# A change to a kernel

A Trainium2 kernel in raw Bass. Each change is traced through the code before it is run; then its result is given, and at the end why.

## The inputs

From the reference program:

~~~python
D_MODEL = 1024
BATCH = 1
SEQ = 256
DEPTH = 1
CHUNK = 64
DN_HEADS = 8
DN_HEAD_DIM = 64
DN_WIDTH = DN_HEADS * DN_HEAD_DIM
CONV_WIDTH = 4
POOL_GROUPS = 4
POOL_WINDOWS = (2, 4, 8, 16)
POOL_WIDTH = D_MODEL // 2
POOL_GROUP_DIM = POOL_WIDTH // POOL_GROUPS
N_BRANCH = 2
IN_WIDTH = 3 * DN_WIDTH + DN_WIDTH + 2 * DN_HEADS + POOL_WIDTH + N_BRANCH * D_MODEL
N_EXPERTS = 32
TOP_K = 4
D_FF = D_MODEL
SWIGLU_LIMIT = 7.0
SWIGLU_ALPHA = 1.702
NORM_EPS = 1e-6
kernel_name = "hybrid_deltanet_pool_moe_block"
_drawn_inputs = setup_inputs
def setup_inputs(seed: int = 0) -> dict:
    key = jax.random.key(seed)
    ks = jax.random.split(key, 24)
    f32 = jnp.float32
    nrm = lambda k, shape, s: jax.random.normal(k, shape, f32) * s
    dt = jnp.exp(jax.random.uniform(ks[4], (DEPTH, DN_HEADS), f32,
                                    math.log(1e-3), math.log(1e-1)))
    return {
        "x": jax.random.normal(ks[0], (BATCH, SEQ, D_MODEL), f32),
        "g_mix": 1.0 + nrm(ks[1], (DEPTH, D_MODEL), 0.02),
        "w_in": nrm(ks[2], (DEPTH, D_MODEL, IN_WIDTH), D_MODEL ** -0.5),
        "conv_w": nrm(ks[3], (DEPTH, CONV_WIDTH, 3 * DN_WIDTH), CONV_WIDTH ** -0.5),
        "a_log": jnp.log(jax.random.uniform(ks[5], (DEPTH, DN_HEADS), f32, 1.0, 16.0)),
        "dt_bias": dt + jnp.log(-jnp.expm1(-dt)),
        "dn_norm": 1.0 + nrm(ks[6], (DEPTH, DN_HEAD_DIM), 0.02),
        "w_up_a": nrm(ks[7], (DEPTH, DN_WIDTH, D_MODEL), DN_WIDTH ** -0.5),
        "pool_w": nrm(ks[8], (DEPTH, POOL_GROUPS, POOL_GROUP_DIM, POOL_GROUP_DIM), POOL_GROUP_DIM ** -0.5),
        "pool_scale": 1.0 + nrm(ks[9], (DEPTH, POOL_WIDTH), 0.02),
        "w_up_b": nrm(ks[10], (DEPTH, POOL_WIDTH, D_MODEL), POOL_WIDTH ** -0.5),
        "w_out": nrm(ks[11], (DEPTH, D_MODEL, D_MODEL), D_MODEL ** -0.5),
        "g_ffn": 1.0 + nrm(ks[12], (DEPTH, D_MODEL), 0.02),
        "w_router": nrm(ks[13], (DEPTH, D_MODEL, N_EXPERTS), D_MODEL ** -0.5),
        "b_router": nrm(ks[14], (DEPTH, N_EXPERTS), 0.01),
        "w_gate_up": nrm(ks[15], (DEPTH, N_EXPERTS, D_MODEL, 2 * D_FF), D_MODEL ** -0.5),
        "b_gate_up": nrm(ks[16], (DEPTH, N_EXPERTS, 2 * D_FF), 0.01),
        "w_down": nrm(ks[17], (DEPTH, N_EXPERTS, D_FF, D_MODEL), D_FF ** -0.5),
        "b_down": nrm(ks[18], (DEPTH, N_EXPERTS, D_MODEL), 0.01),
        "g_final": 1.0 + nrm(ks[19], (D_MODEL,), 0.02),
    }
def setup_inputs(seed=0):
    import zlib
    import numpy as np
    out = dict(_drawn_inputs(seed))
    spreads = {}
    factors = {'dn_norm': 2.827,
     'b_gate_up': 8.0,
     'b_down': 24.017,
     'g_final': 23.0,
     'pool_scale': 3.717,
     'b_router': 3.071}
    for name, (base, spread) in spreads.items():
        noise = np.random.default_rng([zlib.crc32(name.encode()), seed]).standard_normal(out[name].shape)
        drawn = base * np.exp(spread * noise) if base else spread * noise
        out[name] = __import__('jax').numpy.asarray(drawn.astype(out[name].dtype))
    for name, factor in factors.items():
        out[name] = (out[name] * factor).astype(out[name].dtype)
    return out
~~~

## The kernel

This version passes the check below. Parts that the changes do not touch are left out, as marked.

~~~python
from contextlib import ExitStack
import concourse.bass as bass
import numpy as np
from concourse import mybir
F32 = mybir.dt.float32
I32 = mybir.dt.int32
ALU = mybir.AluOpType
ACT = mybir.ActivationFunctionType
AX = mybir.AxisListType
P = 128
D = 1024
L = 256
TT = L // P
KD = D // P
HEADS, HD = 8, 64
HP = HEADS // 2
C = 64
NCH = L // C
SLOTS = HP * NCH
HALF = SLOTS // 2
DN = HEADS * HD
TAPS = 4
POOLS = (2, 4, 8, 16)
UPAD = 16
E = 32
# ... lines 26 to 28 left out
EPS = 1e-6
# ... lines 30 to 32 left out
GU_UNITS = KD
WD_UNITS = F // P // 2
LEVELS = (2, 4, 8, 16, 32)
# ... lines 36 to 42 stand in the diff
PARAMS, _at = {}, 0
for _n, _w in (("conv", 12 * TAPS), ("dn", 1), ("pscale", 4), ("alog", HEADS), ("dtb", HEADS),
# ... lines 45 to 49 left out
def const_table():
# ... lines 51 to 66 left out
    put("upper", e >= c)
    put("m1", (c % 2 == 1) & (e == c - 1))
# ... lines 69 to 74 stand in the diff
K0, Q0, V0, Z0, BA0, U0, GA0 = DN, 0, 2 * DN, 3 * DN, 4 * DN, 4 * DN + 16, 4 * DN + 16 + D // 2
GB0 = GA0 + D
# ... lines 77 to 85 stand in the diff
    n = WUSE.index((kind, i))
    dve = kind in W_ON_DVE
    return n, sum((k in W_ON_DVE) == dve for k, _ in WUSE[:n + 1])
JOBS = ([(n, h) for n in ("KT", "VT", "KK", "KQ", "AT") for h in (0, 1)]
# ... lines 90 to 93 left out
        + [(n, h) for n in ("WT", "U") for h in (0, 1)]
        + [("O", 0), ("DS", 0), ("WS", 1), ("O", 1), ("DS", 1), ("WS", 2), ("O", 2), ("DS", 2),
# ... lines 96 to 112 stand in the diff
    jobs(("KQ", 0), ("KQ", 1), ("AT", 0), ("AT", 1))
    filler(2)
# ... lines 115 to 123 left out
    for n in range(NCH):
# ... lines 125 to 128 left out
        if n < NCH - 1:
            jobs(("DS", n))
            filler()
# ... lines 132 to 139 stand in the diff
def on_act(job):
    return job[0][0:2] in ("KT", "VT", "AT", "TN", "NT", "WT", "U", "O")
def act_number(job):
    return sum(on_act(j) for j in JOBS[:JOB[job] + 1])
def build_program(nc, x, consts, params, w_in, pool_w, w_up_a, w_up_b, w_out, w_router,
                  w_gate_up, b_gate_up, w_down, b_down, g_final, out):
    with ExitStack() as ctx:
        def sb(name, shape, dt=F32):
            return ctx.enter_context(nc.sbuf_tensor(name, shape, dt))
        def sem(name):
            return ctx.enter_context(nc.semaphore(name))
        ps = ctx.enter_context(nc.psum_tensor("ps", [P, 8, 512], F32))
        ring = sb("ring", [P, GU_UNITS + WD_UNITS, UNIT])
        cst = sb("cst", [P, NCONST])
# ... lines 154 to 167 stand in the diff
        flag = sb("flag", [1, 2], I32)
        scr = ring[:, 0:GU_UNITS, :].rearrange("p u n -> p (u n)")
# ... lines 170 to 173 left out
        kT, qT, vT = cq[:, 0:4], cq[:, 4:8], cq[:, 8:12]
        o += 12 * L
        def slots(at):
            return scr[:, at:at + SLOTS * C].rearrange("p (s n) -> p s n", s=SLOTS)
        Kb, kd, vtok, F1, F2, A, qkT, egr = (slots(o + i * SLOTS * C) for i in range(8))
# ... lines 179 to 186 stand in the diff
        sg = zT[:, 0:2, :]
        zsig = F1.rearrange("p s n -> p (s n)").rearrange("p (b n) -> p b n", b=HP)
# ... lines 189 to 191 left out
        oT = kT
        S, Sg, vnew = state[:, 0], state[:, 1], state[:, 2]
        upa = ring[:, GU_UNITS:GU_UNITS + 2, :].rearrange("p u n -> p (u n)").rearrange(
            "p (k n) -> p k n", k=4)
# ... lines 196 to 202 stand in the diff
        selw = mo[:, 5888:6144].rearrange("p (t n) -> p t n", t=TT)
        sel = mo[:, 6144:6272].rearrange("p (t n) -> p t n", t=TT)
# ... lines 205 to 208 left out
        rt = mo[:, 7168:8192]
        h2T = hT
# ... lines 211 to 215 left out
        def cc(name):
            a, w = CONSTS[name]
            return cst[:, a:a + w]
        def pp(name):
# ... lines 220 to 225 stand in the diff
        av, ab, sp_, gtok, beta_t = (sm[:, 16 + 16 * i:32 + 16 * i].rearrange("p (t h) -> p t h", t=TT)
# ... lines 227 to 229 left out
        x_landed = [sem(f"x_landed{t}") for t in range(TT)]
        tables_landed = sem("tables_landed")
        small_landed = sem("small_landed")
        w_landed = [sem(f"w_landed{s}") for s in range(W_SLOTS)]
        upa_landed, upb_landed, wout_landed = sem("upa_landed"), sem("upb_landed"), sem("wout_landed")
# ... lines 235 to 237 left out
        ss_ready, var_sqrt, rstd_ready = sem("ss_ready"), sem("var_sqrt"), sem("rstd_ready")
        xn_ready, xT_done, hT_ready = sem("xn_ready"), sem("xT_done"), sem("hT_ready")
        w_done, w_act, w_dve = sem("w_done"), sem("w_act"), sem("w_dve")
        conv_ready, sig_ready, silu_ready = sem("conv_ready"), sem("sig_ready"), sem("silu_ready")
        sq_ready, sumsq_done, norm_sqrt, normed = (sem("sq_ready"), sem("sumsq_done"),
                                                   sem("norm_sqrt"), sem("normed"))
# ... lines 244 to 246 left out
        rows_done, rows_exp, rows_diff, f_exp, f_ready = (sem("rows_done"), sem("rows_exp"),
                                                          sem("rows_diff"), sem("f_exp"), sem("f_ready"))
        dn_pe, dn_dve, dn_act = sem("dn_pe"), sem("dn_dve"), sem("dn_act")
# ... lines 250 to 256 stand in the diff
            sem("soft_in"), sem("soft_exp"), sem("mask_ready"), sem("count_done"), sem("route_ready"))
# ... lines 258 to 261 left out
        gu_landed = [sem(f"gu_landed{u}") for u in range(GU_UNITS)]
# ... lines 263 to 278 left out
        def flat_banks(first, n):
            return ps[:, first:first + 2, :].rearrange("p b m -> p (b m)").rearrange(
                "p (s n) -> p s n", n=n)
# ... lines 282 to 287 left out
        def chunk(a, n):
            return a.rearrange("p (hp n) c -> p hp n c", hp=HP)[:, :, n, :]
# ... lines 290 to 321 stand in the diff
            def load_unit_wd(e, u):
# ... lines 323 to 325 left out
                        "a (k p) n -> p (a k) n", p=P)).then_inc(wd_landed[u], 16)
# ... lines 327 to 335 stand in the diff
            sp.wait_ge(w_done, wuse("ua", 3)[0] + 1)
            for u in range(WD_UNITS):
                load_unit_wd(0, u)
            def load_expert(i, e):
                sp.wait_ge(bias_used, i)
                load_bias(e)
                for k in range(GU_UNITS):
                    sp.wait_ge(gu_used, GU_UNITS * (i - 1) + k + 1)
# ... lines 344 to 361 left out
        def _(pe):
            def bank_free(kind, i):
                n = wuse(kind, i)[0]
                if n >= 2:
                    k2, i2 = WUSE[n - 2]
                    pe.wait_ge(w_dve if k2 in W_ON_DVE else w_act, wuse(k2, i2)[1])
                return n % 2
            def project(g, b):
                bank = bank_free("in", g)
                if b == 0:
# ... lines 372 to 378 stand in the diff
            def job(name, h):
# ... lines 380 to 384 left out
                if name in ("WS", "O", "DS"):
# ... lines 386 to 397 left out
                    for hp in range(HP):
                        for q in range(2):
                            r = slice(q * C, (q + 1) * C)
                            o_ = banks[q][:, hp * C:(hp + 1) * C]
# ... lines 402 to 405 left out
                            else:
                                if n:
                                    pe.matmul(o_, S[r, hp], chunk(egr, n)[r, hp], start=True, stop=False)
                                mm = pe.matmul(o_, vn[r, hp], chunk(qkT, n)[r, hp], start=n == 0, stop=True)
# ... lines 410 to 419 stand in the diff
                    pe.wait_ge(cols_ready, 1)
                if name == "KQ":
                    pe.wait_ge(normed, 2 * HP)
                if name == "AT":
                    after_job(pe, ("KK", h))
                if name[0] == "M":
                    pe.wait_ge(base_ready, 2 * (h + 1))
                    pe.wait_ge(lt_ready, 2 * LEVELS.index(int(level)) + h + 1)
# ... lines 428 to 436 left out
                for s in range(HALF):
                    sl = h * HALF + s
                    hp, n = sl // NCH, sl % NCH
# ... lines 440 to 464 left out
                project(g, 1)
# ... lines 466 to 476 stand in the diff
                for k in range(KD):
# ... lines 478 to 484 left out
            for t in range(TT):
                for r in range(2):
                    n = 2 * t + r
                    for q in range(2):
                        for i, (m, v) in enumerate(((tri, gtok), (ident, beta_t), (ones_blk, gtok))):
                            o_ = ps[q * C:(q + 1) * C, 6, 64 + 16 * i:80 + 16 * i].rearrange(
# ... lines 491 to 494 left out
            mm.then_inc(cols_done, 1)
# ... lines 496 to 501 stand in the diff
                    for q in range(2):
# ... lines 503 to 515 left out
            for what, *which in ORDER:
# ... lines 517 to 520 left out
                elif what == "pool":
# ... lines 522 to 527 left out
                    mm.then_inc(w_done, 1)
                elif what == "ub":
                    if which[0] == 0:
                        pe.wait_ge(upb_landed, 16)
                        pe.wait_ge(w_act, wuse("pool", 1)[1])
# ... lines 533 to 550 stand in the diff
                    pe.wait_ge(mix_ready, k // 2 + 1)
# ... lines 552 to 577 stand in the diff
                mm = pe.transpose(ps[0:E, 6, 128 + t * P:128 + (t + 1) * P], comb[:, t, 0:E], ident)
# ... lines 579 to 660 left out
        def _(dve):
            steps = [0]
            def step(ins):
                steps[0] += 1
                ins.then_inc(dve_step, 1)
                dve.wait_ge(dve_step, steps[0])
            def add_scaled(o_, a, s, b, o0=ALU.mult, o1=ALU.add):
# ... lines 668 to 682 stand in the diff
                    dve.wait_ge(xT_done, 2 * t + h + 1)
                    dve.tensor_tensor(
                        hT[:, 4 * h:4 * h + 4, t * P:(t + 1) * P],
                        ps[:, 2 + 2 * t + h, :].rearrange("p (k n) -> p k n", k=4),
                        bc(pp("gmix")[:, 4 * h:4 * h + 4], P), ALU.mult).then_inc(hT_ready, 1)
            conv = pp("conv").rearrange("p (b j) -> p b j", b=12)
            def convolve(g):
                dve.wait_ge(w_act, g + 1)
                if g == 0:
                    dve.wait_ge(pads_zeroed, 1)
                for b in (2 * g, 2 * g + 1):
                    step(dve.tensor_scalar(cq[:, b], cpad[:, b, 1:1 + L], conv[:, b, 0:1], None, ALU.mult))
                    for j in range(1, TAPS):
                        ins = add_scaled(cq[:, b], cpad[:, b, 1 + j:1 + j + L], conv[:, b, j:j + 1], cq[:, b])
                        if j < TAPS - 1:
                            step(ins)
                    ins.then_inc(conv_ready, 1)
            def silu(g):
# ... lines 701 to 712 stand in the diff
            step(dve.tensor_tensor(av, bav[:, :, HEADS:], rep(pp("dtb"), TT), ALU.add))
            add_scaled(ab, av, -1.0, av, ALU.mult, ALU.max).then_inc(ba_read, 1)
# ... lines 715 to 719 left out
            add_scaled(gtok, sp_, -1.0, rep(ea, TT), ALU.mult, ALU.mult).then_inc(g_ready, 1)
            dve.wait_ge(g_ready, 1)
            for t in range(TT):
                ins = dve.tensor_tensor(gtri[:, t], rep(tri, HEADS), bc(gtok[:, t], P), ALU.mult)
# ... lines 724 to 726 left out
            dve.tensor_copy(sm[:, 112:160], ps[:, 6, 64:112]).then_inc(cols_ready, 1)
# ... lines 728 to 730 left out
            convolve(3)
# ... lines 732 to 739 stand in the diff
                                   bc(colG, C), ALU.subtract))
            dve.tensor_scalar(F2, diff, 0.0, None, ALU.min).then_inc(rows_diff, 1)
            dve.tensor_scalar(F1, diff, 0.0, None, ALU.max).then_inc(rows_diff, 1)
# ... lines 743 to 752 stand in the diff
                kind = name.rstrip("0123456789")
                dve.wait_ge(dn_pe, JOB[(name, h)] + 1)
                if kind == "WT" and h == 0:
                    dve.wait_ge(lt_ready, 2 * len(LEVELS))
# ... lines 757 to 762 left out
                elif kind in ("WS", "DS"):
                    for q in range(2):
                        r = slice(q * C, (q + 1) * C)
                        v = banks[q][:, 0:HP * C].rearrange("p (s n) -> p s n", n=C)
                        if kind == "WS":
                            ins = dve.tensor_tensor(vnew[r], chunk(U, h)[r], v, ALU.subtract)
                        elif h == 0:
                            ins = dve.tensor_copy(S[r], v)
                        else:
                            ins = dve.tensor_tensor(S[r], Sg[r], v, ALU.add)
                    if kind == "DS":
                        ins.then_inc(s_ready, 1)
                        dve.wait_ge(s_ready, h + 1)
                        ins = dve.tensor_tensor(Sg, S, bc(egl.rearrange("p (hp n) -> p hp n", hp=HP)[
                            :, :, h + 1], C), ALU.mult)
                else:
                    for q in range(2):
# ... lines 780 to 784 left out
                        else:
                            ins = dve.tensor_tensor((A if kind == "KK" else qkT)[r, sl], v,
                                                    (F1 if kind == "KK" else F2)[r, sl], ALU.mult)
                ins.then_inc(dn_dve, 1)
            def gated(kind, i):
# ... lines 790 to 799 stand in the diff
            dve.wait_ge(f_ready, 2)
# ... lines 801 to 825 stand in the diff
                v = xs[:, t, c * 512:(c + 1) * 512]
# ... lines 827 to 846 stand in the diff
            top = rt[:, 192:208].rearrange("p (t e) -> p t e", t=TT)
            soft = rt[:, 224:288].rearrange("p (t e) -> p t e", t=TT)
            den = rt[:, 288:290]
            where = rt[:, 320:384].rearrange("p (t e) -> p t e", t=TT)
            dve.memset(rt[:, 480:488], MARK)
            dve.memset(pos[:, :, NPOS - 1:NPOS], -1.0)
            dve.memset(comb[:, :, NPOS - 1:NPOS], 0.0)
# ... lines 854 to 861 stand in the diff
                step(dve.tensor_copy(top[:, t, TOP_K:8], rt[:, 484:488]))
                step(dve.match_replace(out=left[:, t], in_to_replace=top[:, t], in_values=logit[:, t],
                                       imm_value=GONE))
                ins = dve.tensor_tensor(mask[:, t], logit[:, t, 0:E], left[:, t, 0:E], ALU.is_gt)
# ... lines 866 to 871 left out
            for t in range(TT):
# ... lines 873 to 883 stand in the diff
                    ins = dve.tensor_scalar(sel[:, t], cc("iota")[:, 0:CAP], pos[:, t, bass.ds(i, 1)], None,
# ... lines 885 to 891 left out
            def empty_gather(i):
                dve.wait_ge(turned, i + 1)
                for c in range(2):
                    ins = dve.tensor_tensor(
# ... lines 896 to 926 left out
            for t in range(TT):
# ... lines 928 to 930 left out
                dve.tensor_tensor_reduce(out=junk, in0=xs[:, t], in1=xs[:, t], scale=1.0, scalar=0.0,
                                         op0=ALU.mult, op1=ALU.add,
                                         accum_out=ssx[:, t:t + 1]).then_inc(ssf_ready, 1)
                dve.wait_ge(f_sqrt, t + 1)
                dve.reciprocal(rstd[:, t:t + 1], rstd[:, t:t + 1]).then_inc(rstd_ready, 1)
                dve.wait_ge(rstd_ready, t + 1)
                add_scaled(xn2[:, t], xs[:, t], rstd[:, t:t + 1], gfin, ALU.mult, ALU.mult).then_inc(fin_ready, 1)
        @block.scalar
        def _(act):
            fn = act.activation
# ... lines 941 to 948 stand in the diff
                    w_act, 1)
            def sigmoid(g):
                act.wait_ge(conv_ready, 2 * g + 2)
                act.wait_ge(silu_ready, g)
# ... lines 953 to 964 stand in the diff
            fn(ab, ab, ACT.Exp, scale=-1.0).then_inc(act_step, 1)
            fn(ea, pp("alog"), ACT.Exp)
            act.wait_ge(act_step, 1)
            fn(ab, ab, ACT.Ln, bias=1.0).then_inc(sp_exp, 1)
# ... lines 969 to 978 left out
            fn(egl, colL, ACT.Exp).then_inc(cols_exp, 1)
# ... lines 980 to 986 stand in the diff
            fn(egr, flat_banks(4, C), ACT.Exp).then_inc(rows_exp, 1)
            fn(F2, F2, ACT.Exp).then_inc(f_exp, 1)
            act.wait_ge(rows_diff, 2)
            fn(F1, F1, ACT.Exp, scale=-1.0).then_inc(f_exp, 1)
# ... lines 991 to 994 left out
            for what, *which in ORDER:
                if what == "job" and on_act(tuple(which)):
                    name, h = which
                    act.wait_ge(dn_pe, JOB[(name, h)] + 1)
                    kind = name.rstrip("0123456789")
# ... lines 1000 to 1009 left out
                elif what == "in" and which[1] == 1:
                    g = which[0]
                    kind = GROUPS[g][0]
                    n = wuse("in", g)[0]
                    act.wait_ge(w_done, n + 1)
                    v = ps[:, n % 2, :].rearrange("p (b n) -> p b n", b=2)
                    at = 2 * sum(k == kind for k, _ in GROUPS[:g])
                    if kind == "u":
                        ins = copy(ub[:, 0, at:at + 2, UPAD:], v)
                    elif kind == "z":
                        copy(zT[:, at:at + 2], v)
# ... lines 1021 to 1028 stand in the diff
                    i = which[0]
                    n = wuse("pool", i)[0]
                    act.wait_ge(w_done, n + 1)
                    if i == 0:
                        act.wait_ge(pooled_ready, 4)
                    for b in range(2):
                        g = 2 * i + b
                        ins = fn(ub[:, 1, g, UPAD:], ps[:, n % 2, b * L:(b + 1) * L], ACT.Copy,
                                 scale=pp("pscale")[:, g:g + 1])
                    ins.then_inc(w_act, 1)
# ... lines 1039 to 1051 stand in the diff
            act.wait_ge(combT_done, 1)
            copy(combT, ps[0:E, 6, 128:128 + L]).then_inc(combT_ready, 1)
# ... lines 1054 to 1057 left out
            def expert(i):
                act.wait_ge(gmin_ready, i + 1)
                fn(sig, gmin, ACT.Sigmoid, scale=ALPHA).then_inc(gate_sig, 1)
# ... lines 1061 to 1080 left out
        def _(pool):
            steps = [0]
            def step(ins):
                steps[0] += 1
                ins.then_inc(pool_step, 1)
                pool.wait_ge(pool_step, steps[0])
# ... lines 1087 to 1106 left out
            for h in range(2):
                for src, jobname, m, o_ in ((A, "KK", "m1", T), (AT, "AT", "m1t", TTm)):
                    after_job(pool, (jobname, h))
                    step(tt(hslots(o_, h), hslots(src, h), rep(cc(m), HALF), ALU.mult))
                    tt(hslots(o_, h), rep(eye, HALF), hslots(o_, h), ALU.subtract).then_inc(base_ready, 1)
            for n, b in enumerate(LEVELS):
                for h in range(2):
# ... lines 1114 to 1120 stand in the diff
                u, s2, W = ub[:, 0], ub[:, 1], UPAD + L
# ... lines 1122 to 1125 left out
                inv = cc("inv").rearrange("p (g n) -> p g n", g=4)
# ... lines 1127 to 1164 left out
~~~

## The check

Each version is built for the chip and then run in the instruction-level simulator with its race detector on. The run must end, and the outputs must be finite and agree with the reference within bounds. A version can fail by a data race, a semaphore race, a deadlock, NaN or inf, wrong values, a read of memory that it has not written, or a refusal by the build. The simulator fills memory that was never written with NaN and refuses most reads of bytes that still belong to an earlier tile.

## Change 1, to the kernel above

~~~diff
--- before.py
+++ after.py
@@ -36,7 +36,8 @@
 CONSTS, _at = {}, 0
 for _n, _w in (("ident", P), ("tri", P), ("ones_blk", P), ("ones", P), ("before", P), ("iota", P),
                ("eye", C), ("lower", C), ("upper", C), ("m1", C), ("m1t", C),
-               ("lt2", C), ("lt4", C), ("lt8", C), ("lt16", C), ("lt32", C), ("inv", 4 * UPAD)):
+               ("lt2", C), ("lt4", C), ("lt8", C), ("lt16", C), ("lt32", C), ("inv", 4 * UPAD),
+               ("head_sum", HP * HEADS), ("head_row", HP * P)):
     CONSTS[_n] = (_at, _w)
     _at += _w
 NCONST = _at
@@ -69,6 +70,10 @@
     put("m1t", (e % 2 == 1) & (c == e - 1))
     for b in LEVELS:
         put(f"lt{b}", ((e // b) % 2 == 1) & (c // b == e // b - 1))
+    for hp in range(HP):
+        a, at = CONSTS["head_sum"][0] + hp * HEADS, CONSTS["head_row"][0] + hp * P
+        t[:, a:a + HEADS] = np.arange(HEADS)[None, :] == 2 * hp + r
+        t[:, at:at + P] = p == 2 * hp + j // C
     tok = np.arange(UPAD)
     put("inv", np.concatenate([1.0 / np.minimum(tok + 1, w) for w in POOLS])[None, :])
     return t
@@ -77,9 +82,9 @@
 GROUPS = ([("k", K0), ("k", K0 + 256), ("q", Q0), ("q", Q0 + 256), ("v", V0), ("v", V0 + 256),
            ("u", U0), ("u", U0 + 256)] + [("gb", GB0 + 256 * i) for i in range(4)]
           + [("z", Z0), ("z", Z0 + 256)] + [("ga", GA0 + 256 * i) for i in range(4)])
-W_SLOTS = 2
-WUSE = ([("in", g) for g in range(14)] + [("pool", 0), ("pool", 1)] + [("ub", i) for i in range(4)]
-        + [("in", g) for g in range(14, 18)] + [("ua", i) for i in range(4)]
+W_SLOTS = 4
+WUSE = ([("in", g) for g in range(len(GROUPS))] + [("pool", 0), ("pool", 1)]
+        + [("ub", i) for i in range(4)] + [("ua", i) for i in range(4)]
         + [("wo", i) for i in range(4)])
 W_ON_DVE = ("ub", "ua", "wo")
 def wuse(kind, i):
@@ -96,17 +101,18 @@
            ("WS", 3), ("O", 3)])
 JOB = {j: n for n, j in enumerate(JOBS)}
 def schedule():
-    blocks = iter([("in", g, b) for g in range(6, 14) for b in range(2)]
-                  + [("pool", i, 1) for i in range(2)] + [("ub", i, 1) for i in range(4)]
-                  + [("in", g, b) for g in range(14, 18) for b in range(2)])
+    blocks = iter([("in", g, b) for g in range(6, len(GROUPS)) for b in range(2)]
+                  + [("pool", i, 1) for i in range(2)] + [("ub", i, 1) for i in range(4)])
     order = []
     def jobs(*names):
         order.extend(("job",) + n for n in names)
     def filler(count=1):
         order.extend(b for b in [next(blocks, None) for _ in range(count)] if b)
+    filler()
+    order.append(("qsum",))
     filler(2)
-    order.append(("qsum",))
-    filler(4)
+    order.append(("qspread",))
+    filler(2)
     for name in ("KT", "VT", "KK"):
         jobs((name, 0), (name, 1))
         filler()
@@ -132,8 +138,8 @@
     order.append(("osquare",))
     filler()
     order.append(("osum",))
-    filler(2)
-    order.append(("onorm",))
+    filler()
+    order.append(("ospread",))
     filler(30)
     return order
 ORDER = schedule()
@@ -154,14 +160,12 @@
         par = sb("par", [P, NPARAM])
         xs = sb("xs", [P, TT, D])
         hT = sb("hT", [P, KD, L])
-        wring = sb("wring", [P, W_SLOTS, KD, 256])
+        wring = sb("wring", [P, 2, KD, 256])
         wout = sb("wout", [P, KD, D])
         gates = sb("gates", [P, 2, KD, L])
         zT = sb("zT", [P, HP, L])
         ub = sb("ub", [P, 2, 4, UPAD + L])
         TTm = sb("TTm", [P, SLOTS, C])
-        w_ba = sb("w_ba", [P, KD, 2 * HEADS])
-        poolw = sb("poolw", [P, 4, P])
         wrt = sb("wrt", [P, KD, E])
         state = sb("state", [P, 3, HP, C])
         sm = sb("sm", [P, 512])
@@ -179,8 +183,11 @@
         o += 8 * SLOTS * C
         LT = [slots(o), slots(0)]
         AT, N = slots(SLOTS * C), slots(2 * SLOTS * C)
-        T = gates[:, 0, 0:4].rearrange("p b n -> p (b n)").rearrange("p (s n) -> p s n", s=SLOTS)
-        ktok = gates[:, 0, 4:8].rearrange("p b n -> p (b n)").rearrange("p (s n) -> p s n", s=SLOTS)
+        T, ktok = (wout[:, i].rearrange("p (s n) -> p s n", s=SLOTS) for i in range(2))
+        wslot = [wring[:, 0], wring[:, 1]] + [
+            wout[:, i:i + 2].rearrange("p a n -> p (a n)").rearrange("p (k n) -> p k n", k=KD) for i in (2, 4)]
+        poolw = wout[:, 6, 0:4 * P].rearrange("p (g n) -> p g n", g=4)
+        w_ba = wout[:, 6, 4 * P:5 * P].rearrange("p (k n) -> p k n", k=KD)
         WT, U = A, AT
         xn = cq.rearrange("p b n -> p (b n)")[:, 0:TT * D].rearrange("p (t n) -> p t n", t=TT)
         sq = TTm.rearrange("p s n -> p (s n)").rearrange("p (b n) -> p b n", b=HP)
@@ -196,7 +203,8 @@
         upb = ring[:, GU_UNITS + 2:GU_UNITS + 4, :].rearrange("p u n -> p (u n)").rearrange(
             "p (k n) -> p k n", k=4)
         mo = wout.rearrange("p k n -> p (k n)")
-        xn2 = mo[:, 0:2048].rearrange("p (t n) -> p t n", t=TT)
+        zx = ub.rearrange("p a b n -> p (a b n)")
+        xn2 = zx[:, 0:2048].rearrange("p (t n) -> p t n", t=TT)
         xe = mo[:, 2048:2560].rearrange("p (k n) -> p k n", k=KD)
         gmin, sig, act_t, act_a, actT, outS = (mo[:, 2560 + 512 * i:3072 + 512 * i] for i in range(6))
         ctS = mo[:, 5632:5888]
@@ -220,6 +228,8 @@
             a, w = PARAMS[name]
             return par[:, a:a + w]
         ident, ones, ones_blk, tri, eye = cc("ident"), cc("ones"), cc("ones_blk"), cc("tri"), cc("eye")
+        head_sum, head_row = cc("head_sum"), cc("head_row")
+        inv_rows = sm[0:HEADS, 256:512]
         ssx, rstd = sm[:, 0:2], sm[:, 2:4]
         ones_c = sm[:, 4:5]
         eps_c = sm[:, 5:6]
@@ -250,7 +260,7 @@
         tok_scaled, base_ready, lt_ready = sem("tok_scaled"), sem("base_ready"), sem("lt_ready")
         qg_ready, s_ready = sem("qg_ready"), sem("s_ready")
         z_ready, pooled_ready, pool_step = sem("z_ready"), sem("pooled_ready"), sem("pool_step")
-        o_sq, o_sumsq, o_sqrt, o_ready = sem("o_sq"), sem("o_sumsq"), sem("o_sqrt"), sem("o_ready")
+        inv_ready, norms_spread, o_ready = sem("inv_ready"), sem("norms_spread"), sem("o_ready")
         mix_ready, x1_ready, xn2_ready = sem("mix_ready"), sem("x1_ready"), sem("xn2_ready")
         x2T_done, h2T_ready, logits_done = sem("x2T_done"), sem("h2T_ready"), sem("logits_done")
         soft_in, soft_exp, mask_ready, count_done, route_ready = (
@@ -290,32 +300,28 @@
         block = ctx.enter_context(nc.Block())
         @block.sync
         def _(sp):
+            for t in range(TT):
+                sp.dma_start(xs[:, t], x[t * P:(t + 1) * P, :]).then_inc(x_landed[t], 16)
             sp.dma_start(cst[:], consts).then_inc(tables_landed, 16)
             sp.dma_start(par[:], params).then_inc(tables_landed, 16)
-            for t in range(TT):
-                sp.dma_start(xs[:, t], x[t * P:(t + 1) * P, :]).then_inc(x_landed[t], 16)
             w_rows = w_in.rearrange("(k p) n -> p k n", p=P)
             def load_group(g):
                 if g >= W_SLOTS:
                     sp.wait_ge(w_done, wuse("in", g - W_SLOTS)[0] + 1)
                 col = GROUPS[g][1]
-                sp.dma_start(wring[:, g % W_SLOTS], w_rows[:, :, col:col + 256]).then_inc(
+                sp.dma_start(wslot[g % W_SLOTS], w_rows[:, :, col:col + 256]).then_inc(
                     w_landed[g % W_SLOTS], 16)
             load_group(0)
-            sp.dma_start(w_ba[:], w_rows[:, :, BA0:BA0 + 2 * HEADS]).then_inc(small_landed, 16)
+            sp.dma_start(w_ba, w_rows[:, :, BA0:BA0 + 2 * HEADS]).then_inc(small_landed, 16)
             load_group(1)
-            sp.dma_start(poolw[:], pool_w.rearrange("g c d -> c g d")).then_inc(small_landed, 16)
+            sp.dma_start(poolw, pool_w.rearrange("g c d -> c g d")).then_inc(small_landed, 16)
             sp.dma_start(wrt[:], w_router.rearrange("(k p) e -> p k e", p=P)).then_inc(small_landed, 16)
             for g in range(2, len(GROUPS)):
                 load_group(g)
-                if g == 6:
+                if g == 7:
                     sp.dma_start(upb, w_up_b.rearrange("(k p) n -> p k n", p=P)).then_inc(upb_landed, 16)
-                if g == 8:
+                if g == 9:
                     sp.dma_start(upa, w_up_a.rearrange("(k p) n -> p k n", p=P)).then_inc(upa_landed, 16)
-                if g in (9, 10):
-                    a = (g - 9) * 4
-                    sp.dma_start(wout[:, a:a + 4], w_out.rearrange("(k p) n -> p k n", p=P)[
-                        :, a:a + 4, :]).then_inc(wout_landed, 16)
             def load_unit_gu(e, k):
                 sp.dma_start(ring[:, k, :], w_gate_up[bass.ds(e, 1), k * P:(k + 1) * P, :].rearrange(
                     "a p n -> p (a n)")).then_inc(gu_landed[k], 16)
@@ -327,9 +333,14 @@
             def load_bias(e):
                 sp.dma_start(b_gu, b_gate_up[bass.ds(e, 1), :]).then_inc(bias_landed, 16)
             sp.wait_ge(o_ready, HP)
-            for k in range(GU_UNITS):
+            for k in range(4):
                 load_unit_gu(0, k)
-            sp.wait_ge(w_done, wuse("in", len(GROUPS) - 1)[0] + 1)
+            sp.wait_ge(w_done, wuse("pool", 1)[0] + 1)
+            for a in (0, 4):
+                sp.dma_start(wout[:, a:a + 4], w_out.rearrange("(k p) n -> p k n", p=P)[
+                    :, a:a + 4, :]).then_inc(wout_landed, 16)
+            for k in range(4, GU_UNITS):
+                load_unit_gu(0, k)
             load_bias(0)
             sp.dma_start(b_dn, b_down).then_inc(late_landed, 16)
             sp.dma_start(gfin, g_final.to_broadcast([P, D])).then_inc(late_landed, 16)
@@ -372,7 +383,7 @@
                     pe.wait_ge(w_landed[g % W_SLOTS], 16 * (g // W_SLOTS + 1))
                 for k in range(KD):
                     mm = pe.matmul(ps[:, bank, b * L:(b + 1) * L],
-                                   wring[:, g % W_SLOTS, k, b * P:(b + 1) * P], hT[:, k, :],
+                                   wslot[g % W_SLOTS][:, k, b * P:(b + 1) * P], hT[:, k, :],
                                    start=k == 0, stop=k == KD - 1)
                 if b == 1:
                     mm.then_inc(w_done, 1)
@@ -410,10 +421,9 @@
                     mm.then_inc(dn_pe, 1)
                     return
                 if (name, h) == ("KT", 0):
-                    pe.wait_ge(normed, HP)
+                    pe.wait_ge(normed, 2 * HP)
                     pe.wait_ge(rows_diff, 1)
                     pe.wait_ge(rows_exp, 1)
-                    pe.wait_ge(norm_sqrt, 2)
                 if name == "VT":
                     pe.wait_ge(silu_ready, 6)
                 if (name, h) == ("VT", 0):
@@ -466,11 +476,19 @@
             def sums_of_squares(i):
                 pe.wait_ge(sq_ready, i + 1)
                 if i:
-                    pe.wait_ge(norm_sqrt, 1)
+                    pe.wait_ge(norm_sqrt, i)
                 for hp in range(HP):
-                    mm = pe.matmul(ps[:, 2 + hp // 2, (hp % 2) * L:(hp % 2 + 1) * L], ones_blk,
-                                   sq[:, hp], start=True, stop=True)
+                    mm = pe.matmul(ps[0:HEADS, 7, 0:L], head_sum[:, hp * HEADS:(hp + 1) * HEADS],
+                                   sq[:, hp], start=hp == 0, stop=hp == HP - 1)
                 mm.then_inc(sumsq_done, 1)
+            def spread_norms(i):
+                pe.wait_ge(inv_ready, i + 1)
+                if i == 1:
+                    pe.wait_ge(normed, HP)
+                for hp in range(HP):
+                    mm = pe.matmul(ps[:, (2, 2, 6)[i] + hp // 2, (hp % 2) * L:(hp % 2 + 1) * L],
+                                   head_row[0:HEADS, hp * P:(hp + 1) * P], inv_rows, start=True, stop=True)
+                mm.then_inc(norms_spread, 1)
             group(0)
             pe.wait_ge(small_landed, 48)
             for t in range(TT):
@@ -496,6 +514,7 @@
             group(3)
             sums_of_squares(0)
             group(4)
+            spread_norms(0)
             pe.wait_ge(g_ready, 2)
             for hp in range(HP):
                 for t in range(TT):
@@ -533,18 +552,18 @@
                     up_project("ub", which[0], upb, ub[:, 1, :, UPAD:])
                 elif what == "qsum":
                     sums_of_squares(1)
+                elif what == "qspread":
+                    spread_norms(1)
+                elif what == "ospread":
+                    spread_norms(2)
                 elif what == "osum":
-                    pe.wait_ge(o_sq, 1)
-                    for hp in range(HP):
-                        mm = pe.matmul(ps[:, 2 + hp // 2, (hp % 2) * L:(hp % 2 + 1) * L], ones_blk,
-                                       sq[:, hp], start=True, stop=True)
-                    mm.then_inc(o_sumsq, 1)
+                    sums_of_squares(2)
             pe.wait_ge(upa_landed, 16)
             pe.wait_ge(o_ready, HP)
             for i in range(4):
                 up_project("ua", i, upa, zT)
             pe.wait_ge(wout_landed, 32)
-            for i in range(4):
+            def mix_out(i):
                 t, c = i // 2, i % 2
                 bank = bank_free("wo", i)
                 for k in range(KD):
@@ -552,26 +571,34 @@
                     mm = pe.matmul(ps[:, bank, :], gates[:, 0, k, t * P:(t + 1) * P],
                                    wout[:, k, c * 512:(c + 1) * 512], start=k == 0, stop=k == KD - 1)
                 mm.then_inc(w_done, 1)
-            for t in range(TT):
+            def turn(t):
                 pe.wait_ge(xn2_ready, t + 1)
                 for k in range(KD):
                     mm = pe.transpose(ps[:, 2 + 2 * t + k // 4, (k % 4) * P:(k % 4 + 1) * P],
                                       xn2[:, t, k * P:(k + 1) * P], ident)
                     if k % 4 == 3:
                         mm.then_inc(x2T_done, 1)
-            for t in range(TT):
+            def route(t):
                 pe.wait_ge(h2T_ready, 2 * t + 2)
                 for k in range(KD):
-                    mm = pe.matmul(ps[:, 6, t * E:(t + 1) * E], h2T[:, k, t * P:(t + 1) * P], wrt[:, k],
+                    mm = pe.matmul(ps[:, 6 + t, 0:E], h2T[:, k, t * P:(t + 1) * P], wrt[:, k],
                                    start=k == 0, stop=k == KD - 1)
                 mm.then_inc(logits_done, 1)
+            mix_out(0)
+            mix_out(1)
+            mix_out(2)
+            turn(0)
+            mix_out(3)
+            route(0)
+            turn(1)
+            route(1)
             mask = rt[:, 64:64 + TT * E].rearrange("p (t e) -> p t e", t=TT)
             pe.wait_ge(mask_ready, 1)
-            pe.matmul(ps[:, 7, 0:E], cc("before"), mask[:, 0], start=True, stop=True)
-            pe.matmul(ps[:, 7, E:2 * E], ones, mask[:, 0], start=True, stop=False)
-            pe.matmul(ps[:, 7, E:2 * E], cc("before"), mask[:, 1], start=False, stop=True)
-            pe.matmul(ps[0:1, 7, 64:64 + E], ones[:, 0:1], mask[:, 0], start=True, stop=False)
-            pe.matmul(ps[0:1, 7, 64:64 + E], ones[:, 0:1], mask[:, 1], start=False, stop=True).then_inc(
+            pe.matmul(ps[:, 2, 0:E], cc("before"), mask[:, 0], start=True, stop=True)
+            pe.matmul(ps[:, 2, E:2 * E], ones, mask[:, 0], start=True, stop=False)
+            pe.matmul(ps[:, 2, E:2 * E], cc("before"), mask[:, 1], start=False, stop=True)
+            pe.matmul(ps[0:1, 2, 64:64 + E], ones[:, 0:1], mask[:, 0], start=True, stop=False)
+            pe.matmul(ps[0:1, 2, 64:64 + E], ones[:, 0:1], mask[:, 1], start=False, stop=True).then_inc(
                 count_done, 1)
             pe.wait_ge(flag_ready, 1)
             for t in range(TT):
@@ -668,15 +695,20 @@
                 return dve.scalar_tensor_tensor(out=o_, in0=a, scalar=s, in1=b, op0=o0, op1=o1)
             dve.memset(eps_c, EPS).then_inc(zero_ready, 1)
             junk = zT.rearrange("p b n -> p (b n)")
-            for t in range(TT):
-                dve.wait_ge(x_landed[t], 16)
+            def mean_square(t):
                 step(dve.tensor_tensor_reduce(out=junk, in0=xs[:, t], in1=xs[:, t], scale=1.0, scalar=0.0,
                                               op0=ALU.mult, op1=ALU.add, accum_out=ssx[:, t:t + 1]))
-            dve.tensor_scalar(ssx, ssx, 1.0 / D, EPS, ALU.mult, ALU.add).then_inc(ss_ready, 1)
-            dve.wait_ge(var_sqrt, 1)
-            step(dve.reciprocal(rstd, rstd))
-            for t in range(TT):
-                dve.tensor_scalar(xn[:, t], xs[:, t], rstd[:, t:t + 1], None, ALU.mult).then_inc(xn_ready, 1)
+                dve.tensor_scalar(ssx[:, t:t + 1], ssx[:, t:t + 1], 1.0 / D, EPS, ALU.mult, ALU.add).then_inc(
+                    ss_ready, 1)
+            def scale_rows(n, t, o_, ready):
+                dve.wait_ge(var_sqrt, n + 1)
+                step(dve.reciprocal(rstd[:, t:t + 1], rstd[:, t:t + 1]))
+                dve.tensor_scalar(o_[:, t], xs[:, t], rstd[:, t:t + 1], None, ALU.mult).then_inc(ready, 1)
+            for t in range(TT):
+                dve.wait_ge(x_landed[t], 16)
+                mean_square(t)
+            for t in range(TT):
+                scale_rows(t, t, xn, xn_ready)
             dve.wait_ge(tables_landed, 32)
             for t in range(TT):
                 for h in range(2):
@@ -701,12 +733,16 @@
                 dve.wait_ge(sig_ready, g + 1)
                 dve.tensor_tensor(cq[:, 2 * g:2 * g + 2], cq[:, 2 * g:2 * g + 2], sg, ALU.mult).then_inc(
                     silu_ready, 1)
+            def invert_norms(i):
+                dve.wait_ge(norm_sqrt, i + 1)
+                dve.reciprocal(inv_rows, inv_rows).then_inc(inv_ready, 1)
+            def spread(i, hp):
+                return ps[:, (2, 2, 6)[i] + hp // 2, (hp % 2) * L:(hp % 2 + 1) * L]
             def normalise(i):
-                dve.wait_ge(norm_sqrt, i + 1)
-                step(dve.reciprocal(sq, sq))
+                dve.wait_ge(norms_spread, i + 1)
                 for hp in range(HP):
                     v = (kT, qT)[i][:, hp]
-                    add_scaled(v, v, (1.0, HD ** -0.5)[i], sq[:, hp], ALU.mult, ALU.mult).then_inc(normed, 1)
+                    add_scaled(v, v, (1.0, HD ** -0.5)[i], spread(i, hp), ALU.mult, ALU.mult).then_inc(normed, 1)
             convolve(0)
             dve.wait_ge(ba_done, 1)
             bav = ps[:, 6, 0:32].rearrange("p (t n) -> p t n", t=TT)
@@ -732,8 +768,9 @@
             silu(3)
             dve.wait_ge(cols_exp, 1)
             dve.tensor_tensor(bEG, colB, eG, ALU.mult).then_inc(cols_all, 1)
+            invert_norms(0)
+            convolve(4)
             normalise(0)
-            convolve(4)
             dve.wait_ge(rows_done, 1)
             diff = Kb
             step(dve.tensor_tensor(diff, flat_banks(4, C),
@@ -743,10 +780,6 @@
             silu(4)
             convolve(5)
             silu(5)
-            normalise(1)
-            dve.wait_ge(rows_exp, 1)
-            dve.wait_ge(normed, 2 * HP)
-            dve.tensor_tensor(egr, egr, qT.rearrange("p b (n c) -> p (b n) c", c=C), ALU.mult).then_inc(qg_ready, 1)
             dest = {"KT": ktok, "VT": vtok, "AT": AT, "TN": T, "NT": TTm, "WT": WT, "U": U}
             def empty(name, h):
                 banks = bank_q((name, h))
@@ -790,10 +823,8 @@
                 n, count = wuse(kind, i)
                 dve.wait_ge(w_done, n + 1)
                 side = 1 if kind == "ub" else 0
-                if i == 0 and kind == "ub":
-                    dve.wait_ge(w_act, wuse("in", 11)[1])
-                if i == 0 and kind == "ua":
-                    dve.wait_ge(w_act, wuse("in", 17)[1])
+                if i == 0:
+                    dve.wait_ge(w_act, wuse("in", len(GROUPS) - 1)[1])
                 v = gates[:, side, 2 * i:2 * i + 2]
                 dve.tensor_tensor(v, v, ps[:, n % 2, :].rearrange("p (b n) -> p b n", b=2),
                                   ALU.mult).then_inc(w_dve, 1)
@@ -801,25 +832,33 @@
             for what, *which in ORDER:
                 if what == "job":
                     empty(*which)
-                elif what == "ub" and which[0]:
+                elif what == "ub":
                     gated("ub", which[0])
-                elif (what, *which) == ("ub", 0, 1):
+                elif (what, *which) == ("in", 14, 1):
                     dve.wait_ge(w_act, wuse("in", 13)[1])
                     dve.tensor_tensor(zT[:], zT[:], zsig, ALU.mult).then_inc(z_ready, 1)
-                    gated("ub", 0)
-                elif what == "onorm":
-                    dve.wait_ge(o_sqrt, 1)
-                    step(dve.reciprocal(sq, sq))
+                elif what == "qsum":
+                    invert_norms(1)
+                elif what == "qspread":
+                    normalise(1)
+                    dve.wait_ge(rows_exp, 1)
+                    dve.wait_ge(normed, 2 * HP)
+                    dve.tensor_tensor(egr, egr, qT.rearrange("p b (n c) -> p (b n) c", c=C),
+                                      ALU.mult).then_inc(qg_ready, 1)
+                elif what == "osum":
+                    invert_norms(2)
+                elif what == "ospread":
+                    dve.wait_ge(norms_spread, 3)
                     dve.wait_ge(z_ready, 1)
                     for hp in range(HP):
-                        step(add_scaled(zT[:, hp], zT[:, hp], pp("dn"), sq[:, hp], ALU.mult, ALU.mult))
+                        step(add_scaled(zT[:, hp], zT[:, hp], pp("dn"), spread(2, hp), ALU.mult, ALU.mult))
                         dve.tensor_tensor(zT[:, hp], oT[:, hp], zT[:, hp], ALU.mult).then_inc(o_ready, 1)
             for i in range(4):
                 gated("ua", i)
                 dve.wait_ge(w_dve, wuse("ua", i)[1])
                 dve.tensor_tensor(gates[:, 0, 2 * i:2 * i + 2], gates[:, 0, 2 * i:2 * i + 2],
                                   gates[:, 1, 2 * i:2 * i + 2], ALU.add).then_inc(mix_ready, 1)
-            for i in range(4):
+            def add_mixer(i):
                 t, c = i // 2, i % 2
                 n, count = wuse("wo", i)
                 dve.wait_ge(w_done, n + 1)
@@ -827,20 +866,22 @@
                 dve.tensor_tensor(v, v, ps[:, n % 2, :], ALU.add).then_inc(w_dve, 1)
                 if c == 1:
                     dve.wait_ge(w_dve, count)
-                    step(dve.tensor_tensor_reduce(out=junk, in0=xs[:, t], in1=xs[:, t], scale=1.0, scalar=0.0,
-                                                  op0=ALU.mult, op1=ALU.add, accum_out=ssx[:, t:t + 1]))
-            dve.tensor_scalar(ssx, ssx, 1.0 / D, EPS, ALU.mult, ALU.add).then_inc(ss_ready, 1)
-            dve.wait_ge(var_sqrt, 2)
-            step(dve.reciprocal(rstd, rstd))
-            for t in range(TT):
-                dve.tensor_scalar(xn2[:, t], xs[:, t], rstd[:, t:t + 1], None, ALU.mult).then_inc(xn2_ready, 1)
-            for t in range(TT):
+                    mean_square(t)
+            def empty_turned(t):
                 for h in range(2):
                     dve.wait_ge(x2T_done, 2 * t + h + 1)
                     dve.tensor_tensor(
                         h2T[:, 4 * h:4 * h + 4, t * P:(t + 1) * P],
                         ps[:, 2 + 2 * t + h, :].rearrange("p (k n) -> p k n", k=4),
                         bc(pp("gffn")[:, 4 * h:4 * h + 4], P), ALU.mult).then_inc(h2T_ready, 1)
+            add_mixer(0)
+            add_mixer(1)
+            scale_rows(2, 0, xn2, xn2_ready)
+            add_mixer(2)
+            empty_turned(0)
+            add_mixer(3)
+            scale_rows(3, 1, xn2, xn2_ready)
+            empty_turned(1)
             logit = rt[:, 512:512 + TT * (E + 4)].rearrange("p (t e) -> p t e", t=TT)
             mask = rt[:, 64:128].rearrange("p (t e) -> p t e", t=TT)
             left = rt[:, 640:640 + TT * (E + 4)].rearrange("p (t e) -> p t e", t=TT)
@@ -854,8 +895,8 @@
             dve.memset(outS, 0.0).then_inc(out_copied, 1)
             dve.memset(ctS, 0.0).then_inc(zero_ready, 1)
             for t in range(TT):
-                dve.wait_ge(logits_done, TT)
-                step(dve.tensor_tensor(logit[:, t, 0:E], ps[:, 6, t * E:(t + 1) * E], pp("brouter"), ALU.add))
+                dve.wait_ge(logits_done, t + 1)
+                step(dve.tensor_tensor(logit[:, t, 0:E], ps[:, 6 + t, 0:E], pp("brouter"), ALU.add))
                 step(dve.tensor_copy(logit[:, t, E:E + 4], rt[:, 480:484]))
                 step(dve.max(out=top[:, t], in_=logit[:, t, 0:E]))
                 dve.tensor_scalar(soft[:, t], logit[:, t, 0:E], top[:, t, 0:1], None, ALU.subtract).then_inc(soft_in, 1)
@@ -873,11 +914,11 @@
                 step(dve.tensor_scalar(comb[:, t, 0:ROUNDS * E].rearrange("p (r e) -> p r e", r=ROUNDS),
                                        rep(soft[:, t], ROUNDS), den[:, t:t + 1], None, ALU.mult))
             dve.wait_ge(count_done, 1)
-            step(add_scaled(where, ps[:, 7, 0:TT * E].rearrange("p (t e) -> p t e", t=TT), 1.0, mask,
+            step(add_scaled(where, ps[:, 2, 0:TT * E].rearrange("p (t e) -> p t e", t=TT), 1.0, mask,
                             ALU.add, ALU.mult))
             for r in range(ROUNDS):
                 step(dve.tensor_scalar(pos[:, :, r * E:(r + 1) * E], where, -1.0 - r * CAP, None, ALU.add))
-            step(dve.tensor_reduce(rt[0:1, 490:491], ps[0:1, 7, 64:64 + E], AX.X, ALU.max))
+            step(dve.tensor_reduce(rt[0:1, 490:491], ps[0:1, 2, 64:64 + E], AX.X, ALU.max))
             dve.tensor_copy(flag[0:1, 0:1], rt[0:1, 490:491]).then_inc(flag_ready, 1)
             def build_sel(i):
                 for t in range(TT):
@@ -941,8 +982,11 @@
             def copy(o_, i_):
                 return act.copy(o_, i_)
             act.wait_ge(zero_ready, 1)
-            act.wait_ge(ss_ready, 1)
-            fn(rstd, ssx, ACT.Sqrt).then_inc(var_sqrt, 1)
+            def root(n, t):
+                act.wait_ge(ss_ready, n + 1)
+                fn(rstd[:, t:t + 1], ssx[:, t:t + 1], ACT.Sqrt).then_inc(var_sqrt, 1)
+            root(0, 0)
+            root(1, 1)
             def to_conv(g):
                 act.wait_ge(w_done, g + 1)
                 copy(cpad[:, 2 * g:2 * g + 2, 4:], ps[:, g % 2, :].rearrange("p (b n) -> p b n", b=2)).then_inc(
@@ -953,12 +997,14 @@
                 fn(sg, cq[:, 2 * g:2 * g + 2], ACT.Sigmoid).then_inc(sig_ready, 1)
             def square(i):
                 act.wait_ge(silu_ready, 2 * i + 2)
-                act.wait_ge(normed, HP * i)
+                if i:
+                    act.wait_ge(sumsq_done, i)
                 fn(sq, (kT, qT)[i], ACT.Square).then_inc(sq_ready, 1)
-            def norm_root(done, count, ready, scale=1.0):
-                act.wait_ge(done, count)
-                fn(sq, flat_banks(2, L), ACT.Sqrt, bias=eps_c,
-                   scale=scale).then_inc(ready, 1)
+            def norm_root(i, scale=1.0):
+                act.wait_ge(sumsq_done, i + 1)
+                if i:
+                    act.wait_ge(norms_spread, i)
+                fn(inv_rows, ps[0:HEADS, 7, 0:L], ACT.Sqrt, bias=eps_c[0:HEADS], scale=scale).then_inc(norm_sqrt, 1)
             to_conv(0)
             act.wait_ge(ba_read, 1)
             act.wait_ge(tables_landed, 32)
@@ -980,7 +1026,7 @@
             sigmoid(2)
             to_conv(3)
             sigmoid(3)
-            norm_root(sumsq_done, 1, norm_sqrt)
+            norm_root(0)
             square(1)
             to_conv(4)
             act.wait_ge(rows_diff, 1)
@@ -1021,8 +1067,6 @@
                         after_job(act, ("KK", 1))
                         ins = fn(zsig[:, at:at + 2], v, ACT.Sigmoid)
                     else:
-                        if kind == "ga" and at == 0:
-                            act.wait_ge(dn_pe, JOB[("M32", 1)] + 1)
                         ins = fn(gates[:, 1 if kind == "gb" else 0, at:at + 2], v, ACT.Sigmoid)
                     ins.then_inc(w_act, 1)
                 elif what == "pool":
@@ -1039,13 +1083,13 @@
                 elif what == "osquare":
                     act.wait_ge(dn_dve, len(JOBS))
                     act.wait_ge(dn_act, act_number(("O", NCH - 1)))
-                    fn(sq, oT, ACT.Square).then_inc(o_sq, 1)
+                    fn(sq, oT, ACT.Square).then_inc(sq_ready, 1)
                 elif what == "qsum":
-                    norm_root(sumsq_done, 2, norm_sqrt)
+                    norm_root(1)
                 elif what == "osum":
-                    norm_root(o_sumsq, 1, o_sqrt, 1.0 / HD)
-            act.wait_ge(ss_ready, 2)
-            fn(rstd, ssx, ACT.Sqrt).then_inc(var_sqrt, 1)
+                    norm_root(2, 1.0 / HD)
+            root(2, 0)
+            root(3, 1)
             soft = rt[:, 224:288].rearrange("p (t e) -> p t e", t=TT)
             act.wait_ge(soft_in, TT)
             fn(soft, soft, ACT.Exp).then_inc(soft_exp, 1)
@@ -1114,7 +1158,7 @@
                     if n >= 2:
                         pool.wait_ge(dn_pe, JOB[(f"M{LEVELS[n - 2]}", h)] + 1)
                     tt(hslots(LT[n % 2], h), hslots(AT, h), rep(cc(f"lt{b}"), HALF), ALU.mult).then_inc(lt_ready, 1)
-                if n != 1:
+                if n != len(LEVELS) - 1:
                     continue
                 pool.wait_ge(w_act, wuse("in", 7)[1])
                 after_job(pool, ("KQ", 1))
~~~

### Trace

1. The diff, hunk by hunk.
- Constants: `head_sum` (32 columns) and `head_row` (512 columns) are added and filled.
- `W_SLOTS` goes from 2 to 4. `WUSE` becomes in 0..17, pool 18-19, ub 20-23, ua 24-27, wo 28-31.
- `schedule`: `qspread` and `ospread` are added; fillers run in, pool, ub.
- Buffers: `T`, `ktok` move to `wout[:,0]`, `wout[:,1]`; `wslot` 2, 3 to `wout[:,2:6]`; `poolw`, `w_ba` to `wout[:,6]`; `xn2` to `ub`; `inv_rows = sm[0:8, 256:512]`.
- Semaphores: `inv_ready` and `norms_spread` replace `o_sq`, `o_sumsq`, `o_sqrt`.
- SP: x loads first; `w_out` loads after `o_ready` 4 and `w_done` 20.
- PE: KT waits `normed` 8; sums go to bank 7; spreads to banks 2-3, 2-3, 6-7; `mix_out`/`turn`/`route` interleave; logits in banks 6, 7; counts in bank 2.
- DVE, ACT: per-tile RMS; `invert_norms`, `norm_root` on `inv_rows`; `normalise` reads the spread banks; `square` waits `sumsq_done`.
- Pool: pooling moves to the last level.

2. The opening RMS. ACT `root(0,0)` waits `ss_ready` 1 and reads `ssx[:,0:1]`; DVE meanwhile writes only column 1. `scale_rows(t)` waits `var_sqrt` t+1. Two consecutive `mean_square` calls both write `junk`, and `step` orders them. Counts run 1, 2, later 3, 4, matching `root(2,0)`, `root(3,1)`, `scale_rows(2,..)`, `scale_rows(3,..)`. Each semaphore has one incrementing engine.

3. Norm round 0. ACT `square(0)` gives `sq_ready` 1. PE accumulates four matmuls into `ps[0:8,7,0:256]`, `start` on hp 0 only; `head_sum` selects column 2hp+r. `norm_root(0)` waits `sumsq_done` 1. DVE `invert_norms(0)` waits `norm_sqrt` 1, PE `spread_norms(0)` waits `inv_ready` 1, and `normalise(0)` waits `norms_spread` 1. The spread matmul has K=8, both operands from partition 0, and an output of 256 fp32 columns inside one bank. `add_scaled` takes one PSUM input. Can `square(1)` overwrite `sq` early? It waits `sumsq_done` 1, after the last PE read. The definition of `sm[:, 227-229]` lines is left out, so overlap of `inv_rows` with other `sm` views beyond column 160 cannot be tested.

4. Correction to step 3: the left-out part is source lines 227 to 229, not columns; the printed `sm` views end at column 160, below 256.

5. A cycle in round 0? PE: group(3), sums(0), group(4), spread(0). group(4) needs `w_act` 3 (`to_conv(2)`, before `norm_root(0)`). DVE: `silu(3)`, `invert_norms(0)`, `convolve(4)` needing `w_act` 5. ACT reaches `to_conv(4)` after `square(1)`, which needs `silu_ready` 4, given before the invert. PE has group(4) done before spread(0). No cycle forms.

6. Round 1. `sums_of_squares(1)` waits `norm_sqrt` 1, so bank 7 is free of ACT's read. `norm_root(1)` waits `norms_spread` 1 before rewriting `inv_rows`. `spread_norms(1)` waits `normed` 4, which closes DVE's reads of banks 2-3. KT 0 now waits `normed` 8, covering the reads of spread 1. The removed `norm_sqrt` 2 wait follows from it through `inv_ready` 2. The `egr` product keeps its two waits. Which jobs use banks 6-7 is left out (`bank_q`); `sums(2)` waits `sq_ready` 3, whose square waits all of `dn_dve` and the last `dn_act`, so every job is drained. `spread_norms(2)` writes bank 7 after `inv_ready` 3, hence after ACT's read.

7. Aliases in `wout`. Slot 2 takes groups 2, 6, 10, 14, each after `w_done` of g-4, and `w_landed[g % 4]` counts 16·(g//4+1). May the `w_out` load hit live data? `w_done` 20 means all in groups and pool 1 are complete (matmuls complete in program order), freeing slots, `poolw`, `w_ba`. `o_ready` 4 follows every job, freeing `T` and `ktok`. The removed M32 wait guarded `gates[:,0]`, which no longer holds `T`. `gated` waits `w_act` 18 before reading gates.

8. `zsig` and Pool. The DVE z product at ("in",14,1) waits `w_act` 14; ACT's sigmoid into `F1` waits KK 1. In fillers: 5 before KT, 3 with KT/VT/KK, so in(13,1) is filler 16 and in(14,1) filler 18, both after KK. Pooling after level 32 needs M8 jobs, and the pool block is filler 25; the count of fillers in lines 115 to 123 is left out, so the position is not provable. ACT's pool copy still waits `pooled_ready` 4.

9. The tail on PE. `mix_out(2)` needs `w_dve` of wo 0. `turn(0)` waits `xn2_ready` 1 and writes banks 2-3. `xn2` in `ub`: the ub matmuls precede the wo matmuls, and `scale_rows(2)` follows `w_done` 30. `route(0)` writes bank 6 after `h2T_ready` 2, long after the reads of spread 2. `h2T` is `hT`, last read by in group 17. Count matmuls in bank 2 wait `mask_ready`, later on DVE than `empty_turned(0)`. Logits t=0 are read from bank 6 while `route(1)` writes bank 7: different banks. No cycle: DVE `add_mixer(3)` needs `mix_out(3)`, which needs only wo 1's `w_dve`.

10. What lies in `mo` after the mixer? `rt = mo[:, 7168:8192]` is `wout[:,7,:]`, and `outS` = 2560+512·5 = 5120..5632, `ctS` 5632..5888 are in `wout[:,5]`. `mix_out(3)` reads `wout[:, k, 512:1024]` for k 0..7. DVE's memsets of `rt[:,480:488]`, `outS`, `ctS` come after `empty_turned(1)`, hence after `add_mixer(3)` waited `w_done` 32. Those writes are ordered behind the last PE read. Logit writes come later still.

11. `junk` is `zT`. `add_mixer(1)` writes it after `w_done` 30; the ua matmuls reading `zT` complete earlier in PE order. Its DVE writes (`o_ready`) lie many waited steps back.

12. `rstd` and `ssx` reuse. `root(2,0)` rewrites `rstd[:,0]`; the last DVE read was the opening `xn` scale, consumed by PE and far upstream of `ss_ready` 3. `mean_square(1)` in the tail writes `ssx[:,1]` only. In the final norm, `ssx[:,t]` and `xn2[:,t]` are rewritten after the experts, which follow `turn(1)`.

13. Early PSUM use. Bank 7 at sums(0) and banks 2-3 at spread(0): the `hT` reads of banks 2-5 precede group 0. The rows matmuls use banks 4-5 per `flat_banks(4, C)`. Bank 6 columns 64:112 are read by DVE in a different bank from 7. x DMAs keep their own semaphores; `tables_landed` 32 still counts two DMAs. PE reading `head_sum` follows ACT's `tables_landed` wait through `sq_ready`.

14. Space. Constants grow by 544·4 = 2176 bytes per partition; `w_ba` (512) and `poolw` (2048) leave, a net fall of 384 bytes. The semaphore count falls by one.

15. Weighing. No printed access is left unordered, and every count matches. The riskiest new access is the `w_out` load over `T`, `ktok`, the slots and `poolw`, closed by `sp.wait_ge(o_ready, HP)` and `sp.wait_ge(w_done, wuse("pool", 1)[0] + 1)`. Residual risk lies in the filler positions and job banks that are left out. The version is expected to pass.

Verdict before the run: it passes the check (chance of passing: 62 in 100).

### Result

The version passed the check.

## Why change 1 passed

A near version deadlocked:

~~~text
DeadlockException: Deadlock detected!
simulate(): machine quiescent with 27 timeline(s) still parked — deadlock:
  core 0 I-2365: parked on SemWait { wait: SyncWait { sync_type: semaphore, id: 121, ant_name: Some("w_act"), wait_mode: sem_ge_imm, wait_value: Some(5), wait_reg: None }, receive_overhead_ns: 7 }
  core 0 I-2874: parked on SemWait { wait: SyncWait { sync_type: semaphore, id: 129, ant_name: Some("normed"), wait_mode: sem_ge_imm, wait_value: Some(4), wait_reg: None }, receive_overhead_ns: 8 }
[cut]
~~~

From that version to this one:

~~~diff
--- before.py
+++ after.py
@@ -477,5 +477,5 @@
                 pe.wait_ge(sq_ready, i + 1)
                 if i:
-                    pe.wait_ge(normed, HP * i)
+                    pe.wait_ge(norm_sqrt, i)
                 for hp in range(HP):
                     mm = pe.matmul(ps[0:HEADS, 7, 0:L], head_sum[:, hp * HEADS:(hp + 1) * HEADS],
@@ -484,4 +484,6 @@
             def spread_norms(i):
                 pe.wait_ge(inv_ready, i + 1)
+                if i == 1:
+                    pe.wait_ge(normed, HP)
                 for hp in range(HP):
                     mm = pe.matmul(ps[:, (2, 2, 6)[i] + hp // 2, (hp % 2) * L:(hp % 2 + 1) * L],
@@ -996,8 +998,11 @@
             def square(i):
                 act.wait_ge(silu_ready, 2 * i + 2)
-                act.wait_ge(normed, HP * i)
+                if i:
+                    act.wait_ge(sumsq_done, i)
                 fn(sq, (kT, qT)[i], ACT.Square).then_inc(sq_ready, 1)
             def norm_root(i, scale=1.0):
                 act.wait_ge(sumsq_done, i + 1)
+                if i:
+                    act.wait_ge(norms_spread, i)
                 fn(inv_rows, ps[0:HEADS, 7, 0:L], ACT.Sqrt, bias=eps_c[0:HEADS], scale=scale).then_inc(norm_sqrt, 1)
             to_conv(0)
~~~

The tightest place is the first norm round. The change moves `convolve(4)` ahead of `normalise(0)` on DVE, so `normed` reaches 4 only after `dve.wait_ge(w_act, g + 1)` passes with the value 5. That increment comes from `to_conv(4)`, which ACT issues after `square(1)`.

The near version kept `act.wait_ge(normed, HP * i)` in `square`. ACT then waits for `normed` 4 before `to_conv(4)`, while DVE waits for `w_act` 5 before `normalise(0)`. The message shows I-2365 parked on `w_act` 5 and I-2874 parked on `normed` 4. It names no engines, so these are likely DVE in `convolve(4)` and ACT in `square(1)`.

The rule comes from the code: an engine does not pass an unmet `wait_ge`, so no wait may need an increment that lies behind it. The same line stands in the earlier passing kernel, where `normalise(0)` came before `convolve(4)` and needed nothing from `to_conv(4)`.

This version waits on `sumsq_done` i instead. That is enough, because DVE no longer touches `sq` in `normalise`, and PE's sum matmuls are its last readers. PE gives `sumsq_done` 1 before `group(4)`. The same diff gives the other buffers their own guards: `pe.wait_ge(norm_sqrt, i)` for bank 7, `act.wait_ge(norms_spread, i)` for `inv_rows`, and `pe.wait_ge(normed, HP)` for banks 2-3. The pass is a simulator result; on a chip it is not run.

The trace in hindsight. Step 5 decided it, with step 3's `sumsq_done` wait. It omits that wait from the cycle walk; PE gives it before `group(4)`. Step 15 ranked the `w_out` load riskiest, not this chain.

Step 3's "`sm[:, 227-229]`" named no columns; step 4 corrected it. Step 4's "printed `sm` views end at column 160" holds for the older views that it weighed; the new `inv_rows` itself spans 256 to 512. Step 14's "The semaphore count falls by one" is false: two semaphores replace three, but `w_landed` grows from 2 to 4 with `W_SLOTS`, so the count rises by one. Step 9's "needs only wo 1's `w_dve`" leaves out that PE reaches `mix_out(3)` behind `turn(0)`, which waits `xn2_ready` 1; DVE gives that before `add_mixer(2)`, so no cycle forms.

Step 8's filler numbers follow from the printed `blocks`, but the place of filler 25 among the jobs rested on left-out schedule lines, steps 4, 6 and 13 on unprinted `sm` views and banks, and step 14 on four-byte elements, which `sb` defaults to. The pass settles filler position, job banks and the `inv_rows` overlap in the simulator only.

To carry over. When a raw Bass change swaps two calls in one engine's stream, take every wait on a semaphore that the delayed call increments, and check that the waiting engine does not itself produce, after that wait, what the advanced call needs. When a buffer's last reader changes engine, check that the wait guarding its rewrite covers the new reader, directly or through other engines' waits.
